# A change to a kernel

A Trainium2 kernel in Tile. Each change is traced through the code before it is run; then its result is given, and at the end why.

## The inputs

From the reference program:

~~~python
D_MODEL = 1024
BATCH = 1
SEQ = 512
DEPTH = 1
CONV_WIDTH = D_MODEL // 2
CONV_KERNEL = 31
N_HEADS = 8
HEAD_DIM = 64
ATT_WIDTH = N_HEADS * HEAD_DIM
N_BRANCH = 2
D_FF = -(-8 * D_MODEL // (3 * 256)) * 256
IN_COLS = 2 * CONV_WIDTH + 3 * ATT_WIDTH + N_BRANCH * D_MODEL
Q_BLOCK = 128
EPS = 1e-6
FOX_HEADS = 8
FOX_WIDTH = FOX_HEADS * HEAD_DIM
DIFF_HEADS = 4
DIFF_QK_DIM = 64
DIFF_V_DIM = 2 * DIFF_QK_DIM
DIFF_WIDTH = DIFF_HEADS * DIFF_V_DIM
MIX_WIDTH = FOX_WIDTH + DIFF_WIDTH
D_FF_2 = ((8 * D_MODEL + 767) // 768) * 256
BLOCK_Q = 128
NEG_INF = -1e30
SPLIT_SIZES = (
    FOX_WIDTH,
    FOX_WIDTH,
    FOX_WIDTH,
    FOX_HEADS,
    2 * DIFF_HEADS * DIFF_QK_DIM,
    2 * DIFF_HEADS * DIFF_QK_DIM,
    DIFF_WIDTH,
)
IN_WIDTH = sum(SPLIT_SIZES)
_drawn_inputs = setup_inputs
def setup_inputs(seed=0):
    out = dict(first_inputs(seed))
    for name, value in second_inputs(seed + 1).items():
        if name != "x":
            out[name + "_2"] = value
    return out
def setup_inputs(seed=0):
    import zlib
    import numpy as np
    out = dict(_drawn_inputs(seed))
    spreads = {}
    factors = {'pre_mix_g': 4.247,
     'post_mix_g': 4.002,
     'pre_ffn_g': 4.256,
     'post_ffn_g': 5.415,
     'conv_b': 4.513,
     'conv_ln_g': 7.31,
     'conv_ln_b': 7.859,
     'mix_norm_g_2': 4.346,
     'lambda_q1_2': 200.0,
     'lambda_k1_2': 4.554,
     'lambda_q2_2': 84.72,
     'lambda_k2_2': 23.272,
     'diff_norm_g_2': 24.225,
     'ffn_norm_g_2': 5.349,
     'final_norm_g_2': 23.182}
    for name, (base, spread) in spreads.items():
        noise = np.random.default_rng([zlib.crc32(name.encode()), seed]).standard_normal(out[name].shape)
        drawn = base * np.exp(spread * noise) if base else spread * noise
        out[name] = __import__('jax').numpy.asarray(drawn.astype(out[name].dtype))
    for name, factor in factors.items():
        out[name] = (out[name] * factor).astype(out[name].dtype)
    return out
~~~

## The kernel

This version passes the check below.

~~~python
from contextlib import ExitStack
import numpy as np
import concourse.bass as bass
import concourse.tile as tile
from concourse import mybir
from concourse.act_sets import SETS
F32 = mybir.dt.float32
FR = mybir.dt.float32r
BF = mybir.dt.bfloat16
AF = mybir.ActivationFunctionType
ALU = mybir.AluOpType
AX = mybir.AxisListType
D, S, H, HD = 1024, 512, 8, 64
P, HALF = 128, 256
KC = D // P
FC = 2816 // P
TAPS = 31
EPS = 1e-6
NEG = -1e30
FLT_MAX = 3.4028234e38
SET_ID = {s.name: i for i, s in enumerate(SETS)}
ACT_SET = {
    AF.Exp: SET_ID["natural_log_exp_and_others"],
    AF.Ln: SET_ID["natural_log_exp_and_others"],
    AF.Sigmoid: SET_ID["sigmoid_and_others"],
    AF.Silu: SET_ID["silu_and_others"],
}
VEC = {}
def _vec_layout():
    o = 0
    for name, n in [
        ("ada_b", 48), ("pre_mix_g", 8), ("post_mix_g", 8), ("pre_ffn_g", 8), ("post_ffn_g", 8),
        ("conv_b", 4), ("conv_ln_g", 4), ("conv_ln_b", 4), ("conv_w", 4 * TAPS),
        ("mix_norm_g_2", 8), ("ffn_norm_g_2", 8), ("final_norm_g_2", 8), ("diff_norm_g_2", 1), ("b_forget_2", 1),
    ]:
        VEC[name] = o
        o += n
    return o
NVEC = _vec_layout()
CONST = {}
def _const_layout():
    o = 0
    for name, n in [
        ("ident", 128), ("negtri", 128), ("mask_strict", 128), ("mask_causal", 128),
        ("alibi_l", 512), ("alibi_r", 2048), ("rows", 4), ("heads", 8), ("triones", 512),
    ]:
        CONST[name] = (o, n)
        o += n
    return o
NCONST = _const_layout()
def shape_constants():
    c = np.zeros((P, NCONST), np.float32)
    def put(name, a):
        o, n = CONST[name]
        c[: a.shape[0], o:o + n] = a
    i = np.arange(P)
    put("ident", np.eye(P, dtype=np.float32))
    put("negtri", np.where(i[:, None] >= i[None, :], -1.0, 0.0))
    put("mask_strict", np.where(i[:, None] < i[None, :], 0.0, NEG))
    put("mask_causal", np.where(i[None, :] <= i[:, None], 0.0, NEG))
    t = np.arange(S)
    put("alibi_l", np.stack([t, np.ones(S)]))
    r = np.zeros((2, 4, S))
    for h in range(4):
        slope = 2.0 ** (-2.0 * (h + 1))
        r[0, h] = -slope
        r[1, h] = slope * t
    put("alibi_r", r.reshape(2, 4 * S))
    put("rows", np.tile(np.eye(4), (8, 1)))
    put("heads", np.repeat(np.eye(8), 4, axis=0))
    put("triones", np.concatenate([(i[:, None] <= i[None, :]).astype(np.float32), np.ones((P, S - P))], 1))
    return c
RAW = 4
BUFS = {"w": 12, "h": 16, "o": 16, "s": 12, "c": 34, "g": 2}
BANKS = {"z": 3, "t": 2, "a": 1, "p": 2}
ALL_BANKS = "zzzttapp"
class Kernel:
    def __init__(self, tc, ctx, a):
        self.tc, self.nc, self.a = tc, tc.nc, a
        self.const = ctx.enter_context(tc.tile_pool(name="const", bufs=1))
        self.rawp = ctx.enter_context(tc.tile_pool(name="raw", bufs=RAW))
        self.slots = ctx.enter_context(tc.tile_pool(name="slots", bufs=1))
        self.small = ctx.enter_context(tc.tile_pool(name="small", bufs=16))
        self.psum = ctx.enter_context(tc.tile_pool(name="psum", bufs=1, space=bass.MemoryType.PSUM))
        self.set = self.load = None
        self.in_set = []
        self.n = 0
    def slot(self, tag="s", w=S, dtype=F32, name="s"):
        self.n += 1
        return self.slots.tile([P, w], dtype, name=f"{name}{self.n}", tag=tag, bufs=BUFS[tag], padded_shape=[P, S])
    def pair(self, tag, w=S, name="p"):
        return self.slot(tag, w, FR, name + "h"), self.slot(tag, w, FR, name + "l")
    def bank(self, tag="p", name="b"):
        self.n += 1
        return self.psum.tile([P, S], F32, name=f"{name}{self.n}", tag=tag, bufs=BANKS[tag])
    def tiny(self, name="t"):
        self.n += 1
        return self.small.tile([P, 4], F32, name=f"{name}{self.n}", tag="t")
    def col(self, name, n=KC):
        return self.const.tile([P, n], F32, name=name)
    def act(self, out, in_, func, **kw):
        want = ACT_SET.get(func)
        if want is None:
            return self.nc.scalar.activation(out=out, in_=in_, func=func, **kw)
        if want != self.set:
            load = self.nc.scalar.add_instruction(mybir.InstLoadActFuncSet(
                name=self.nc.get_next_instruction_name(), engine=mybir.EngineType.Activation, ins=[], outs=[],
                act_func_set_id=want))
            for name in self.in_set:
                self.after(load, name)
            self.set, self.load, self.in_set = want, load, [load.ins.name]
        ins = self.nc.scalar.activation(out=out, in_=in_, func=func, **kw)
        self.after(ins, self.load.ins.name)
        self.in_set.append(ins.ins.name)
        return ins
    def after(self, ins, name):
        self.tc.add_manual_dep(ins.ins, name, mybir.DependencyInfo(
            mybir.DependencyClass.NoSync, mybir.DependencyReason.DATA), reason="order of activation tables")
    def stt(self, out, in0, scalar, in1, op0, op1, eng=None):
        (eng or self.nc.vector).scalar_tensor_tensor(out=out, in0=in0, scalar=scalar, in1=in1, op0=op0, op1=op1)
    def mm(self, out, lhsT, rhs, start=False, stop=False):
        self.nc.tensor.matmul(out, lhsT=lhsT, rhs=rhs, start=start, stop=stop, skip_group_check=True)
    def mm3(self, out, a, b, start=False, stop=False):
        self.mm(out, a[0], b[0], start=start)
        self.mm(out, a[0], b[1])
        self.mm(out, a[1], b[0], stop=stop)
    def split(self, hi, lo, src, eng=None):
        self.nc.scalar.copy(out=hi, in_=src)
        (eng or self.nc.vector).tensor_sub(out=lo, in0=src, in1=hi.bitcast(F32))
    def stream(self, items):
        self.items = items
        self.raw, self.units = {}, {}
        self.next_dma = self.next_item = self.got = self.made = 0
    def prefetch(self):
        while self.next_dma < len(self.items) and self.next_dma < self.next_item + RAW:
            i = self.next_dma
            ap = self.items[i][1]
            t = self.rawp.tile([P, ap.shape[-1]], F32, name=f"raw{i}", tag="raw", padded_shape=[P, 1024])
            self.nc.sync.dma_start(out=t, in_=ap)
            self.raw[i] = t
            self.next_dma += 1
    def ready(self, n):
        while self.made < n and self.next_item < len(self.items):
            self.prefetch()
            i = self.next_item
            t = self.raw.pop(i)
            tag, _, f = self.items[i]
            if f is None:
                tiles = []
                for o in range(0, t.shape[-1], S):
                    w = min(S, t.shape[-1] - o)
                    hl = self.pair(tag, w, "w")
                    self.split(hl[0], hl[1], t[:, o:o + w], self.nc.gpsimd if self.made < KC else None)
                    tiles.append(hl)
                self.units[self.made] = tiles
                self.made += 1
            else:
                f(t)
            self.next_item += 1
            self.prefetch()
    def get(self, ahead=0):
        i = self.got
        self.got += 1
        self.ready(i + 1 + ahead)
        return self.units.pop(i)
    @staticmethod
    def blk(unit, c, w=P):
        hi, lo = unit[c * w // S]
        o = c * w % S
        return hi[:, o:o + w], lo[:, o:o + w]
    def rs(self, ss, n, width, tag="s"):
        r = self.slot(tag, width, name="r")
        self.act(r, ss, AF.Ln, scale=1.0 / n, bias=self.eps)
        self.act(r, r, AF.Exp, scale=-0.5)
        return r
    def colsum(self, acc, w, bank="t"):
        hi, lo = self.pair("s", w, "sum")
        self.nc.vector.tensor_copy(out=hi, in_=acc)
        self.nc.vector.tensor_sub(out=lo, in0=acc, in1=hi.bitcast(F32))
        ps = self.bank(bank, "ss")
        self.mm(ps[:, :w], self.ones, hi, start=True)
        self.mm(ps[:, :w], self.ones, lo, stop=True)
        return ps[:, :w]
    def sumsq(self, srcs, w=S):
        acc = None
        for src in srcs:
            sq = self.slot(name="sq")
            if isinstance(src, tuple):
                n = w // len(src)
                for e, part in enumerate(src):
                    self.act(sq[:, e * n:(e + 1) * n], part, AF.Square)
            else:
                self.act(sq[:, :w], src, AF.Square)
            if acc is None:
                acc = sq
            else:
                self.nc.vector.tensor_add(out=acc[:, :w], in0=acc[:, :w], in1=sq[:, :w])
        return acc
    def chain(self, half, y, gp, gs, sh, h, out=None):
        nc, x = self.nc, self.x
        sl = slice(half * HALF, half * HALF + HALF)
        part = lambda t, o: t[o // 2][:, o % 2 * HALF:o % 2 * HALF + HALF]
        if gp is not None:
            y0 = self.slot(name="y0")
            nc.scalar.copy(out=y0, in_=y[0])
            src = [y0] + y[1:]
            acc = self.sumsq(src)
            nc.vector.tensor_add(out=acc[:, :HALF], in0=acc[:, :HALF], in1=acc[:, HALF:])
            r = self.rs(self.colsum(acc[:, :HALF], HALF, "zt"[half]), D, HALF)
            for o in range(KC):
                t = self.slot(w=HALF, name="t")
                self.stt(t, part(src, o), gp[:, o:o + 1], r, ALU.mult, ALU.mult)
                nc.gpsimd.tensor_add(out=x[o][:, sl], in0=x[o][:, sl], in1=t)
        else:
            for o in range(KC):
                nc.vector.tensor_add(out=x[o][:, sl], in0=x[o][:, sl], in1=part(y, o))
        acc = self.sumsq([(x[2 * b][:, sl], x[2 * b + 1][:, sl]) for b in range(4)])
        nc.vector.tensor_add(out=acc[:, :HALF], in0=acc[:, :HALF], in1=acc[:, HALF:])
        r = self.rs(self.colsum(acc[:, :HALF], HALF, "zt"[half]), D, HALF)
        for o in range(KC):
            t = self.slot(w=HALF, name="t")
            self.stt(t, x[o][:, sl], gs[:, o:o + 1], r, ALU.mult, ALU.mult)
            if out is not None:
                nc.sync.dma_start(out=out[o][:, sl], in_=t)
                continue
            hh, hl = h[o][0][:, sl], h[o][1][:, sl]
            if sh is not None:
                self.act(hh, t, AF.Identity, bias=sh[:, o:o + 1])
                self.stt(hl, t, sh[:, o:o + 1], hh.bitcast(F32), ALU.add, ALU.subtract)
            else:
                self.split(hh, hl, t)
    def tile_product(self, h, tag="p"):
        u = self.get()
        ps = self.bank(tag, "pp")
        for c in range(KC):
            self.mm3(ps, self.blk(u, c), h[c], start=c == 0, stop=c == KC - 1)
        return ps
    def half_products(self, units, ps, h, half):
        sl = slice(half * HALF, half * HALF + HALF)
        for j, u in enumerate(units):
            for c in range(KC):
                self.mm3(ps[:, j * HALF:j * HALF + HALF], self.blk(u, c), (h[c][0][:, sl], h[c][1][:, sl]),
                         start=c == 0 and j == 0, stop=c == KC - 1 and j == 1)
    def token_product(self, h):
        ps = [self.bank(t, "tv") for t in "zzzt"]
        for c in range(KC):
            if c % 2 == 0:
                u = self.get()
            for b in range(4):
                ts = slice(b * P, b * P + P)
                self.mm3(ps[b], (h[c][0][:, ts], h[c][1][:, ts]), u[c % 2], start=c == 0, stop=c == KC - 1)
        return ps
    def stacked(self, ps):
        out = []
        for b in range(4):
            two = []
            for e in range(2):
                t = self.slot("c", dtype=FR, name="v")
                v = t.rearrange("p (h e d) -> p h e d", e=2, d=HD)
                src = ps[b][:, e * HALF:e * HALF + HALF].rearrange("p (h d) -> p h d", d=HD)
                self.split(v[:, :, 0, :], v[:, :, 1, :], src)
                two.append(t)
            out.append(two)
        return out
    def residual_product(self, nk, xs, last, args):
        tags = list(ALL_BANKS)
        ya = [self.bank(t, "ya") for t in tags[:4]]
        yb = None
        held = {}
        def half(y, k, hf):
            sl = slice(hf * HALF, hf * HALF + HALF)
            for o in range(KC):
                self.mm3(y[o // 2][:, o % 2 * HALF:o % 2 * HALF + HALF], self.blk(held[k], o),
                         (xs[k][0][:, sl], xs[k][1][:, sl]), start=k == 0 and o % 2 == 0, stop=k == nk - 1 and o % 2 == 1)
        def second(k):
            nonlocal yb
            if yb is None:
                yb = [self.bank(t, "yb") for t in tags[4:]]
            half(yb, k, 1)
            held[k] = xs[k] = None
        for k in range(nk):
            held[k] = self.get()
            half(ya, k, 0)
            if k < nk - last:
                second(k)
        self.chain(0, ya, *args)
        for k in range(nk - last, nk):
            second(k)
        return lambda: self.chain(1, yb, *args)
    def ffn_evac(self, g, gate, up, sl):
        s = self.slot(w=sl.stop - sl.start, name="sg")
        self.act(s, gate, AF.Silu)
        self.nc.vector.tensor_mul(out=s, in0=s, in1=up)
        self.split(g[0][:, sl], g[1][:, sl], s)
    def ffn(self, h, norms):
        first = 4
        new_g = lambda j: self.pair("o" if j < 8 else "c", name="g")
        units = [[self.get(), self.get()] for _ in range(first)]
        g = []
        for hf, tags in enumerate(("zzzt", "tapz")):
            if hf:
                norms()
            sl = slice(hf * HALF, hf * HALF + HALF)
            ps = [self.bank(t, "fh") for t in tags]
            for j in range(first):
                self.half_products(units[j], ps[j], h, hf)
            todo = [(j, ps[j], sl) for j in range(first)] if not hf else todo + [(j, ps[j], sl) for j in range(first)]
        g = [new_g(j) for j in range(first)]
        for j, b, sl in todo:
            self.ffn_evac(g[j], b[:, :HALF], b[:, HALF:], sl)
        ps = todo = None
        units = None
        for j in range(first, FC):
            gate, up = self.tile_product(h, "p"), self.tile_product(h, "z")
            g.append(new_g(j))
            self.ffn_evac(g[j], gate, up, slice(0, S))
        return g
    def kconst(self, name, dtype=None):
        o, n = CONST[name]
        t = self.const.tile([P, n], F32, name="f_" + name) if dtype is None else self.slot(w=n, name="f_" + name)
        self.nc.scalar.dma_start(out=t, in_=self.a["consts"][:, o:o + n])
        if dtype is None:
            return t
        r = self.const.tile([P, n], dtype, name="k_" + name)
        self.nc.vector.tensor_copy(out=r, in_=t)
        return r
    def query_key(self, h, qd, kd, p):
        qd[p], kd[p] = self.pair("c", name="q"), self.pair("c", name="k")
        self.query_key_evac(self.tile_product(h), self.tile_product(h), qd[p], kd[p], slice(0, S))
    def query_key_evac(self, q_ps, k_ps, q, k, sl):
        self.act(q[0][:, sl], q_ps, AF.Copy, scale=0.125)
        self.stt(q[1][:, sl], q_ps, 0.125, q[0][:, sl].bitcast(F32), ALU.mult, ALU.subtract)
        self.split(k[0][:, sl], k[1][:, sl], k_ps)
    def run(self):
        nc, a = self.nc, self.a
        vec = self.const.tile([P, NVEC], F32, name="vec")
        V = self.V = lambda name, i=0, n=1: vec[:, VEC[name] + i:VEC[name] + i + n]
        mods = self.col("mods", 48)
        self.eps = self.col("eps", 1)
        nc.vector.memset(self.eps, EPS)
        x = self.x = [self.slot("c", name="x") for _ in range(KC)]
        for c in range(KC):
            nc.sync.dma_start(out=x[c], in_=a["x_t"][c])
        cb = [self.slot("c", name="cb") for _ in range(2)]
        for e in range(2):
            nc.scalar.dma_start(out=cb[e], in_=a["c"][:, e * S:e * S + S].to_broadcast([P, S]))
        nc.scalar.dma_start(out=vec, in_=a["vec"])
        fill = self.slot(w=P, name="fill")
        self.ones = self.const.tile([P, P], FR, name="ones")
        self.negones = self.const.tile([P, P], FR, name="negones")
        nc.vector.memset(fill, 1.0)
        nc.vector.tensor_copy(out=self.ones, in_=fill)
        nc.vector.tensor_scalar(out=self.negones, in0=fill, scalar1=-1.0, scalar2=None, op0=ALU.mult)
        def ada(j):
            def f(t):
                for e in range(2):
                    nc.vector.tensor_tensor_reduce(
                        out=t[:, e * S:e * S + S], in0=t[:, e * S:e * S + S], in1=cb[e], scale=1.0,
                        scalar=mods[:, j:j + 1] if e else V("ada_b", j), op0=ALU.mult, op1=ALU.add, accum_out=mods[:, j:j + 1])
            return None, a["ada_t"][j], f
        def w(name, js, tags="w"):
            return [(tags[min(n, len(tags) - 1)], a[name][j], None) for n, j in enumerate(js)]
        items = []
        for k in range(KC):
            items += [ada(8 + k), ada(k)] + w("w_u", [k])
        items += w("w_qk", [0, 4]) + w("w_v", range(4))
        later = []
        for n in range(H):
            if n % 2 and n < 7:
                later += w("w_qk", [(n + 1) // 2, 4 + (n + 1) // 2])
            later += w("w_g", [2 * n, 2 * n + 1])
        later += w("w_co", range(4)) + w("w_ao", range(4))
        mods_left = list(range(16, 24)) + list(range(32, 40)) + list(range(24, 32))
        for n, it in enumerate(later):
            items += [it]
            if n % 5 != 4 and mods_left:
                items += [ada(mods_left.pop(0))]
        assert not mods_left
        items += w("w_o", range(8), "wwwccccc")
        items += w("w_fi", range(8), "wwwccccc")
        for j in range(8):
            items += w("w_fi", [8 + j]) + [ada(40 + j)]
        items += w("w_fi", range(16, 2 * FC))
        items += w("w_fo", range(FC - 8)) + w("w_fo", range(FC - 8, FC), "wwwooooc")
        items += w("w_fqk", [0, 4, 1, 5, 2, 6], "wwwccc")
        items += [("w", a["w_flog"], None)] + w("w_fv", range(4)) + w("w_fqk", [3, 7])
        items += w("w_dqk", [0, 4]) + w("w_dv", range(4))
        for p in range(1, 4):
            items += w("w_dqk", [p, 4 + p])
        items += w("w_out_f", range(4)) + w("w_out_d", range(4), "wwwc")
        items += w("w_fi2", range(8), "wwwccccc") + w("w_fi2", range(8, 2 * FC))
        items += w("w_fo2", range(FC - 8)) + w("w_fo2", range(FC - 8, FC), "wwwooooc")
        self.stream(items)
        self.prefetch()
        for e in range(2):
            self.act(cb[e], cb[e], AF.Silu)
        r = self.rs(self.colsum(self.sumsq(x), S), D, S, "c")
        gs1 = self.col("gs1")
        h = []
        ps = [self.bank(t, "u") for t in ALL_BANKS]
        for k in range(KC):
            u = self.get()
            nc.vector.tensor_scalar(out=gs1[:, k:k + 1], in0=mods[:, 8 + k:9 + k], scalar1=1.0,
                                    scalar2=V("pre_mix_g", k), op0=ALU.add, op1=ALU.mult)
            t = self.slot(name="t")
            hh, hl = self.pair("h", name="h")
            self.stt(t, x[k], gs1[:, k:k + 1], r, ALU.mult, ALU.mult)
            self.act(hh, t, AF.Identity, bias=mods[:, k:k + 1])
            self.stt(hl, t, mods[:, k:k + 1], hh.bitcast(F32), ALU.add, ALU.subtract)
            h.append((hh, hl))
            for o in (0, 4, 1, 5, 2, 6, 3, 7):
                self.mm3(ps[o], self.blk(u, o), h[k], start=k == 0, stop=k == KC - 1)
        x = self.x = r = None
        ug = []
        for j in range(4):
            ug.append(self.slot("c", name="u"))
            self.act(ug[j], ps[4 + j], AF.Sigmoid)
            nc.vector.tensor_mul(out=ug[j], in0=ug[j], in1=ps[j])
        ps = None
        self.ident = self.kconst("ident")
        self.ident_b = self.const.tile([P, P], BF, name="ident_b")
        nc.vector.tensor_copy(out=self.ident_b, in_=self.ident)
        self.negtri = self.kconst("negtri", FR)
        self.mask_strict = self.kconst("mask_strict", BF)
        self.mask_causal = self.kconst("mask_causal", BF)
        y = [self.slot("c", name="y") for _ in range(4)]
        qd, kd = {}, {}
        self.query_key(h, qd, kd, 0)
        vs = self.stacked(self.token_product(h))
        self.conv_pool(ug, y)
        att, gate = [], []
        todo = self.stick_logits(qd[0], kd[0], 0)
        for hd in range(H):
            p = hd // 2
            z, todo = todo, None
            sp = self.stick_keep(z)
            if hd + 1 < H:
                n = hd + 1
                if hd % 2 and hd < 7:
                    self.query_key(h, qd, kd, n // 2)
                todo = self.stick_logits(qd[n // 2], kd[n // 2], n)
            if hd % 2 == 0:
                both = self.slot(name="att")
            self.head_sum(self.stick_weights(z, sp), vs, hd, both)
            if hd % 2:
                att.append(self.pair("o", name="att"))
                self.split(att[p][0], att[p][1], both)
                qd.pop(p), kd.pop(p)
            for j in range(2):
                ps = self.tile_product(h)
                gate.append(self.slot("c", name="gate"))
                nc.scalar.copy(out=gate[-1], in_=ps)
            if hd == 2:
                self.conv_vector(ug, y)
        vs = ug = None
        conv = self.conv_norm(y)
        y = None
        for j in range(16):
            self.act(gate[j], gate[j], AF.Sigmoid)
        for j in range(8):
            if j % 2 == 0:
                u = self.get()
            ps = self.bank(name="yc")
            for c in range(4):
                self.mm3(ps, self.blk(u, j % 2 * 4 + c), conv[c], start=c == 0, stop=c == 3)
            nc.vector.tensor_mul(out=gate[j], in0=gate[j], in1=ps)
        conv = None
        x = self.x = [self.slot("c", name="x") for _ in range(KC)]
        for c in range(KC):
            self.after(nc.scalar.dma_start(out=x[c], in_=a["x_t"][c]), self.load.ins.name)
        merged = []
        for j in range(8):
            if j % 2 == 0:
                u = self.get()
            ps = self.bank(name="ya")
            for c in range(4):
                self.mm3(ps, self.blk(u, j % 2 * 4 + c), att[c], start=c == 0, stop=c == 3)
            t = gate[8 + j]
            nc.vector.tensor_mul(out=t, in0=t, in1=ps)
            nc.vector.tensor_add(out=t, in0=t, in1=gate[j])
            merged.append(self.pair("o" if j < 4 else "c", name="m"))
            self.split(merged[j][0], merged[j][1], t)
        att = gate = None
        gp1, gs2, gp2 = self.col("gp1"), self.col("gs2"), self.col("gp2")
        nc.vector.tensor_mul(out=gp1, in0=mods[:, 16:24], in1=V("post_mix_g", 0, 8))
        self.stt(gs2, mods[:, 32:40], 1.0, V("pre_ffn_g", 0, 8), ALU.add, ALU.mult)
        new_h = lambda: [self.pair("h", name="h") for _ in range(KC)]
        h = new_h()
        norms = self.residual_product(KC, merged, 8, (gp1, gs2, mods[:, 24:32], h))
        g = self.ffn(h, norms)
        cb = None
        nc.vector.tensor_mul(out=gp2, in0=mods[:, 40:48], in1=V("post_ffn_g", 0, 8))
        h = new_h()
        norms = self.residual_product(FC, g, 8, (gp2, V("mix_norm_g_2", 0, 8), None, h))
        units = [[self.get(), self.get()] for _ in range(3)]
        for p in range(3):
            qd[p], kd[p] = self.pair("c", name="q"), self.pair("c", name="k")
        for hf, tags in enumerate(("zzz", "tap")):
            if hf:
                norms()
            sl = slice(hf * HALF, hf * HALF + HALF)
            ps = [self.bank(t, "qk") for t in tags]
            for p in range(3):
                self.half_products(units[p], ps[p], h, hf)
            for p in range(3):
                self.query_key_evac(ps[p][:, :HALF], ps[p][:, HALF:], qd[p], kd[p], sl)
        ps = None
        units = None
        rows = self.forget_rows(h)
        vs = self.stacked(self.token_product(h))
        fox = []
        todo = self.fox_logits(qd, kd, rows, 0)
        for hd in range(H):
            e, rc = self.softmax(todo)
            self.scaled(e, rc)
            todo = None
            if hd == 3:
                self.query_key(h, qd, kd, 3)
            if hd + 1 < H:
                todo = self.fox_logits(qd, kd, rows, hd + 1)
            if hd % 2 == 0:
                both = self.slot(name="fox")
            self.head_sum(self.transposed(e), vs, hd, both)
            if hd % 2:
                fox.append(self.pair("o", name="fox"))
                self.split(fox[hd // 2][0], fox[hd // 2][1], both)
                qd.pop(hd // 2), kd.pop(hd // 2)
        vs = rows = None
        self.query_key(h, qd, kd, 0)
        dv = [self.pair("c", name="dv") for _ in range(4)]
        for b, ps in enumerate(self.token_product(h)):
            self.split(dv[b][0], dv[b][1], ps)
        self.diff_start()
        diff = []
        for p in range(4):
            if p:
                self.query_key(h, qd, kd, p)
            diff.append(self.diff(qd.pop(p), kd.pop(p), dv, p))
        dv = None
        x = self.x
        for j in range(8):
            if j % 2 == 0:
                u = self.get()
            ps = self.bank(name="yf")
            for c in range(4):
                self.mm3(ps, self.blk(u, j % 2 * 4 + c), fox[c], start=c == 0, stop=c == 3)
            nc.vector.tensor_add(out=x[j], in0=x[j], in1=ps)
        fox = None
        h = new_h()
        norms = self.residual_product(4, diff, 4, (None, V("ffn_norm_g_2", 0, 8), None, h))
        g = self.ffn(h, norms)
        self.residual_product(FC, g, 8, (None, V("final_norm_g_2", 0, 8), None, None, a["out"]))()
    def conv_tap(self, u, y, c, k):
        nc, V = self.nc, self.V
        w, d = V("conv_w", c * TAPS + k), TAPS - 1 - k
        if d == 0:
            nc.vector.tensor_scalar(out=y[c], in0=u[c], scalar1=w, scalar2=V("conv_b", c), op0=ALU.mult, op1=ALU.add)
        else:
            self.stt(y[c][:, d:], u[c][:, :S - d], w, y[c][:, d:], ALU.mult, ALU.add)
    def conv_vector(self, u, y):
        for k in range(TAPS - 1, -1, -1):
            for c in (0, 1):
                self.conv_tap(u, y, c, k)
    def conv_pool(self, u, y):
        nc, V = self.nc, self.V
        for k in range(TAPS - 1, -1, -1):
            d = TAPS - 1 - k
            for c in (2, 3):
                w = V("conv_w", c * TAPS + k)
                if d == 0:
                    nc.gpsimd.tensor_scalar(out=y[c], in0=u[c], scalar1=w, scalar2=V("conv_b", c), op0=ALU.mult, op1=ALU.add)
                else:
                    t = self.slot("g", name="g")
                    nc.gpsimd.tensor_scalar(out=t[:, d:], in0=u[c][:, :S - d], scalar1=w, scalar2=None, op0=ALU.mult)
                    nc.gpsimd.tensor_add(out=y[c][:, d:], in0=y[c][:, d:], in1=t[:, d:])
    def conv_norm(self, y):
        nc, V = self.nc, self.V
        acc = self.slot(name="acc")
        nc.vector.tensor_add(out=acc, in0=y[0], in1=y[1])
        nc.vector.tensor_add(out=acc, in0=acc, in1=y[2])
        nc.vector.tensor_add(out=acc, in0=acc, in1=y[3])
        mean = self.slot(name="mean")
        nc.scalar.mul(out=mean, in_=self.colsum(acc, S, "p"), mul=1.0 / (4 * P))
        for c in range(4):
            nc.vector.tensor_sub(out=y[c], in0=y[c], in1=mean)
        r = self.rs(self.colsum(self.sumsq(y), S, "p"), 4 * P, S)
        out = []
        for c in range(4):
            nc.vector.tensor_mul(out=y[c], in0=y[c], in1=r)
            self.act(y[c], y[c], AF.Silu, scale=V("conv_ln_g", c), bias=V("conv_ln_b", c))
        for c in range(4):
            out.append(self.pair("o", name="co"))
            self.split(out[c][0], out[c][1], y[c])
        return out
    T_AT = {0: (0, 0), 1: (1, 0), 3: (1, 384), 2: (2, 0)}
    T_W = (512, 512, 256)
    Q_AT = {3: (0, 0), 2: (1, 0), 0: (1, 384), 1: (2, 0)}
    def head_sum(self, at, vs, hd, dst):
        nc = self.nc
        ps = self.bank("a", "av")
        for i in (0, 1, 3, 2):
            b, o = self.T_AT[i]
            w = S - P * i
            v = vs[i][hd // 4][:, hd % 4 * P:hd % 4 * P + P]
            self.mm(ps[:, i * P:], v, at[b][0][:, o:o + w], start=i == 0)
            self.mm(ps[:, i * P:], v, at[b][1][:, o:o + w], stop=i == 2)
        rows = slice(64 * (hd % 2), 64 * (hd % 2) + 64)
        nc.scalar.copy(out=dst[rows], in_=ps[HD:])
        nc.vector.tensor_add(out=dst[rows], in0=dst[rows], in1=ps[:HD])
    def stick_logits(self, q, k, hd):
        rows = slice(64 * (hd % 2), 64 * (hd % 2) + 64)
        z = [self.bank(t) for t in ("zzz", "ttz")[hd % 2]]
        seen = set()
        for i in (0, 1, 3, 2):
            b, o = self.T_AT[i]
            ks = slice(i * P, i * P + P)
            self.mm3(z[b][:, o:o + S - P * i], (k[0][rows, ks], k[1][rows, ks]), (q[0][rows, i * P:], q[1][rows, i * P:]),
                     start=b not in seen)
            seen.add(b)
            self.mm(z[b][:, o:o + P], self.ident_b, self.mask_strict, stop=True)
        return z
    def stick_keep(self, z):
        sp = []
        for b in range(3):
            w = self.T_W[b]
            t = self.slot(w=w, name="e")
            self.act(t, z[b][:, :w], AF.Abs)
            self.act(t, t, AF.Exp, scale=-1.0)
            self.act(t, t, AF.Ln, bias=1.0)
            self.stt(t, z[b][:, :w], 0.0, t, ALU.max, ALU.add)
            sp.append(self.pair("s", w, "sp"))
            self.split(sp[b][0], sp[b][1], t)
        return sp
    def stick_weights(self, z, sp):
        for i in (0, 1, 3, 2):
            b, o = self.T_AT[i]
            for j in range(i, 4):
                bj, oj = self.T_AT[j]
                w = S - P * j
                oi = o + P * (j - i)
                for part in sp[bj]:
                    self.mm(z[b][:, oi:oi + w], self.negtri if j == i else self.negones, part[:, oj:oj + w], stop=True)
        ah = []
        for b in range(3):
            w = self.T_W[b]
            t = self.slot(w=w, name="e")
            self.act(t, z[b][:, :w], AF.Exp)
            ah.append(self.pair("s", w, "a"))
            self.split(ah[b][0], ah[b][1], t)
        return ah
    def forget_rows(self, h):
        nc, V = self.nc, self.V
        u = self.get()
        ps = self.bank("p", "fl")
        for c in range(KC):
            self.mm3(ps[:32, :], self.blk(u, c, 32), h[c], start=c == 0, stop=c == KC - 1)
        z, e = self.slot(name="fz"), self.slot(name="fe")
        self.act(z[:32], ps[:32], AF.Identity, bias=V("b_forget_2")[:32])
        self.act(e[:32], z[:32], AF.Abs)
        self.act(e[:32], e[:32], AF.Exp, scale=-1.0)
        self.act(e[:32], e[:32], AF.Ln, bias=1.0)
        self.stt(z[:32], z[:32], 0.0, e[:32], ALU.min, ALU.subtract)
        tri, tri_r = self.slot(name="tri"), self.slot(dtype=FR, name="trir")
        o, n = CONST["triones"]
        nc.sync.dma_start(out=tri, in_=self.a["consts"][:, o:o + n])
        nc.vector.tensor_copy(out=tri_r, in_=tri)
        tp = self.bank("p", "ft")
        for j in range(4):
            nc.tensor.transpose(tp[:, 32 * j:32 * j + 32], z[:32, j * P:j * P + P], self.ident[:32, :32])
        f = self.pair("s", P, "ft")
        self.split(f[0], f[1], tp[:, :P])
        cp = self.bank("p", "fc")
        for j in range(4):
            for e_ in range(2):
                self.mm(cp[:32, j * P:], f[e_][:, 32 * j:32 * j + 32], tri_r[:, :S - j * P], start=j == 0 and e_ == 0, stop=True)
        ch, cl = self.pair("s", name="ch")
        self.split(ch[:32], cl[:32], cp[:32])
        rows, heads, sel = self.col("rowsel", 4), self.col("headsel", 8), self.col("rowsel2", 4)
        for t, nm in ((rows, "rows"), (heads, "heads")):
            o, n = CONST[nm]
            nc.sync.dma_start(out=t, in_=self.a["consts"][:, o:o + n])
        nc.vector.tensor_add(out=sel[:, 0:1], in0=rows[:, 2:3], in1=rows[:, 3:4])
        nc.vector.tensor_add(out=sel[:, 1:2], in0=rows[:, 0:1], in1=rows[:, 1:2])
        nc.vector.tensor_scalar(out=sel[:, 2:4], in0=rows[:, 2:4], scalar1=-1.0, scalar2=None, op0=ALU.mult)
        L, R = self.slot("c", name="L"), self.slot("c", dtype=FR, name="R")
        hi, lo = ch[:32].bitcast(F32), cl[:32].bitcast(F32)
        for dst, a_, b_, c_ in ((L, rows[:32, 0:1], rows[:32, 1:2], sel[:32, 0:1]), (R, sel[:32, 2:3], sel[:32, 3:4], sel[:32, 1:2])):
            t = self.slot(name="rt")
            nc.vector.tensor_scalar(out=t[:32], in0=lo, scalar1=b_, scalar2=c_, op0=ALU.mult, op1=ALU.add)
            self.stt(dst[:32], hi, a_, t[:32], ALU.mult, ALU.add)
        return L, R, heads
    def logits(self, q, k, rows, bias):
        z = [self.bank("z") for _ in range(3)]
        seen = set()
        for i in (3, 2, 0, 1):
            b, o = self.Q_AT[i]
            w = P * (i + 1)
            dst = z[b][:, o:o + w]
            ts = slice(i * P, i * P + P)
            self.mm3(dst, (q[0][rows, ts], q[1][rows, ts]), (k[0][rows, :w], k[1][rows, :w]), start=b not in seen)
            seen.add(b)
            self.mm(dst, bias[0][:, ts], bias[1][:, :w])
            self.mm(z[b][:, o + i * P:o + w], self.ident_b, self.mask_causal, stop=True)
        return z
    def softmax(self, z):
        nc = self.nc
        nm, rs, rc = self.tiny("nm"), self.tiny("rs"), self.tiny("rc")
        e = [self.slot(w=w, name="e") for w in self.T_W]
        for i in (3, 2, 0, 1):
            b, o = self.Q_AT[i]
            w = P * (i + 1)
            nc.vector.reduce_max(out=nm[:, i:i + 1], in_=z[b][:, o:o + w], axis=AX.X, negate=True)
            self.act(e[b][:, o:o + w], z[b][:, o:o + w], AF.Exp, bias=nm[:, i:i + 1], accum_out=rs[:, i:i + 1])
        nc.vector.reciprocal(out=rc, in_=rs)
        return e, rc
    def transposed(self, e):
        out = []
        for bt, js in enumerate(((0,), (1, 3), (2,))):
            tp = self.bank("t", "tp")
            for j in js:
                ot = self.T_AT[j][1]
                for i in range(j, 4):
                    b, o = self.Q_AT[i]
                    self.nc.tensor.transpose(tp[:, ot + P * (i - j):ot + P * (i - j) + P], e[b][:, o + j * P:o + j * P + P], self.ident)
            w = self.T_W[bt]
            out.append(self.pair("s", w, "pt"))
            self.split(out[bt][0], out[bt][1], tp[:, :w])
        return out
    def fox_logits(self, qd, kd, frows, hd):
        L, R, heads = frows
        Lh = self.slot(dtype=FR, name="Lh")
        self.nc.vector.tensor_scalar(out=Lh[:32], in0=L[:32], scalar1=heads[:32, hd:hd + 1], scalar2=None, op0=ALU.mult)
        rows = slice(64 * (hd % 2), 64 * (hd % 2) + 64)
        return self.logits(qd[hd // 2], kd[hd // 2], rows, (Lh[:32], R[:32]))
    def scaled(self, e, c):
        for i in (3, 2, 0, 1):
            b, o = self.Q_AT[i]
            cs = slice(o, o + P * (i + 1))
            self.nc.vector.tensor_scalar(out=e[b][:, cs], in0=e[b][:, cs], scalar1=c[:, i:i + 1], scalar2=None, op0=ALU.mult)
    def diff_start(self):
        nc, V, a = self.nc, self.V, self.a
        lamv = self.slot(w=256, name="lamv")
        nc.sync.dma_start(out=lamv, in_=a["lam"].to_broadcast([P, 256]))
        lam = self.lam = self.col("lam", 4)
        for e in range(2):
            q = lamv[:, 128 * e:128 * e + 64]
            nc.vector.tensor_tensor_reduce(out=q, in0=q, in1=lamv[:, 128 * e + 64:128 * e + 128], scale=1.0, scalar=0.0,
                                           op0=ALU.mult, op1=ALU.add, accum_out=lam[:, e:e + 1])
        self.act(lam[:, 0:2], lam[:, 0:2], AF.Exp)
        lam_init = 0.8 - 0.6
        nc.vector.tensor_sub(out=lam[:, 2:3], in0=lam[:, 0:1], in1=lam[:, 1:2])
        nc.vector.tensor_scalar(out=lam[:, 2:3], in0=lam[:, 2:3], scalar1=lam_init, scalar2=None, op0=ALU.add)
        nc.vector.tensor_scalar(out=lam[:, 3:4], in0=V("diff_norm_g_2"), scalar1=1.0 - lam_init, scalar2=None, op0=ALU.mult)
        self.alibi_l = self.const.tile([P, S], FR, name="alibi_l")
        t = self.slot(name="al")
        o, n = CONST["alibi_l"]
        nc.sync.dma_start(out=t[:2], in_=a["consts"][:2, o:o + n])
        nc.vector.tensor_copy(out=self.alibi_l[:2], in_=t[:2])
    def diff(self, q, k, dv, hd):
        nc, a, lam = self.nc, self.a, self.lam
        t, ar = self.slot(name="ar"), self.slot(dtype=FR, name="arr")
        o, _ = CONST["alibi_r"]
        nc.sync.dma_start(out=t[:2], in_=a["consts"][:2, o + hd * S:o + hd * S + S])
        nc.vector.tensor_copy(out=ar[:2], in_=t[:2])
        es = [self.softmax(self.logits(q, k, slice(64 * m, 64 * m + 64), (self.alibi_l[:2], ar[:2]))) for m in range(2)]
        (e1, r1), (e2, r2) = es
        es = None
        s2 = self.tiny("s2")
        nc.vector.tensor_scalar(out=s2, in0=r2, scalar1=lam[:, 2:3], scalar2=None, op0=ALU.mult)
        for i in (3, 2, 0, 1):
            b, o = self.Q_AT[i]
            cs = slice(o, o + P * (i + 1))
            nc.vector.tensor_scalar(out=e2[b][:, cs], in0=e2[b][:, cs], scalar1=s2[:, i:i + 1], scalar2=None, op0=ALU.mult)
            self.stt(e1[b][:, cs], e1[b][:, cs], r1[:, i:i + 1], e2[b][:, cs], ALU.mult, ALU.subtract)
        e2 = None
        pt = self.transposed(e1)
        e1 = None
        ps = self.bank("a", "av")
        for j in (0, 1, 3, 2):
            b, o = self.T_AT[j]
            w = S - P * j
            vc = slice(hd * P, hd * P + P)
            self.mm3(ps[:, j * P:], (dv[j][0][:, vc], dv[j][1][:, vc]), (pt[b][0][:, o:o + w], pt[b][1][:, o:o + w]),
                     start=j == 0, stop=j == 2)
        pt = None
        t = self.slot(name="cl")
        nc.vector.tensor_scalar(out=t, in0=ps, scalar1=1e20, scalar2=-1e20, op0=ALU.min, op1=ALU.max)
        self.act(t, t, AF.Square, scale=1.0 / 64)
        ss = self.colsum(t, S)
        m, big, ok = self.slot(name="ms"), self.slot(name="mb"), self.slot(name="ok")
        thr, per, top = FLT_MAX / 4096, 4096.0 / P, 2.0 ** 60
        nc.vector.tensor_scalar(out=m, in0=ss, scalar1=top / per, scalar2=None, op0=ALU.min)
        nc.vector.tensor_scalar(out=big, in0=ss, scalar1=top / per, scalar2=thr, op0=ALU.max, op1=ALU.min)
        nc.vector.tensor_scalar(out=ok, in0=ss, scalar1=thr, scalar2=None, op0=ALU.is_lt)
        self.act(m, m, AF.Ln, scale=per, bias=self.eps)
        self.act(big, big, AF.Ln, scale=per / top)
        nc.vector.tensor_add(out=m, in0=m, in1=big)
        self.act(m, m, AF.Exp, scale=-0.5)
        nc.vector.tensor_mul(out=m, in0=m, in1=ok)
        self.stt(t, ps, lam[:, 3:4], m, ALU.mult, ALU.mult)
        out = self.pair("o", name="diff")
        self.split(out[0], out[1], t)
        return out
def chunks(w):
    return np.ascontiguousarray(w.reshape(w.shape[0] // P, P, w.shape[1]))
def tiles(w, per=1):
    k, n = w.shape
    t = w.reshape(k // P, P, n // (P * per), per, P).transpose(2, 1, 3, 0, 4)
    return np.ascontiguousarray(t.reshape(n // (P * per), P, per * k))
def chunk_pairs(w):
    k, n = w.shape
    return np.ascontiguousarray(w.reshape(k // (2 * P), 2, P, n).transpose(0, 2, 1, 3).reshape(k // (2 * P), P, 2 * n))
def interleaved(a, b):
    return np.ascontiguousarray(np.stack([tiles(a), tiles(b)], 1).reshape(-1, P, a.shape[0]))
def device_inputs(i):
    i = {k: np.asarray(v) for k, v in i.items()}
    vec = np.zeros((P, NVEC), np.float32)
    def put(name, v, n):
        vec[: v.shape[0], VEC[name]:VEC[name] + n] = v
    def cols(v):
        return v.reshape(-1, P).T
    for name in ("ada_b", "pre_mix_g", "post_mix_g", "pre_ffn_g", "post_ffn_g", "conv_b", "conv_ln_g", "conv_ln_b",
                 "mix_norm_g_2", "ffn_norm_g_2", "diff_norm_g_2"):
        v = cols(i[name][0])
        put(name, v, v.shape[1])
    put("final_norm_g_2", cols(i["final_norm_g_2"]), 8)
    cw = i["conv_w"][0]
    put("conv_w", cw.T.reshape(4, P, TAPS).transpose(1, 0, 2).reshape(P, 4 * TAPS), 4 * TAPS)
    put("b_forget_2", np.repeat(i["b_forget_2"][0], 4)[:, None], 1)
    w_in, w2 = i["w_in"][0], i["w_in_2"][0]
    ff = i["w_ffn_in"][0]
    fl = np.repeat(w2[:, 1536:1544], 4, axis=1)
    return {
        "x_t": chunks(i["x"][0].T),
        "c": i["c"],
        "vec": vec,
        "consts": shape_constants(),
        "lam": np.concatenate([i[f"lambda_{n}_2"] for n in ("q1", "k1", "q2", "k2")], 1),
        "ada_t": np.ascontiguousarray(i["ada_w"][0].T.reshape(48, P, D)),
        "w_u": chunks(w_in[:, :1024]),
        "w_qk": tiles(w_in[:, 1024:2048]),
        "w_v": chunk_pairs(w_in[:, 2048:2560]),
        "w_g": tiles(w_in[:, 2560:]),
        "w_co": tiles(i["w_conv_out"][0], 2),
        "w_ao": tiles(i["w_att_out"][0], 2),
        "w_o": chunks(i["w_o"][0]),
        "w_fi": interleaved(ff[:, :2816], ff[:, 2816:]),
        "w_fo": chunks(i["w_ffn_out"][0]),
        "w_fqk": tiles(w2[:, :1024]),
        "w_flog": np.ascontiguousarray(fl.reshape(KC, P, 32).transpose(1, 0, 2).reshape(P, KC * 32)),
        "w_fv": chunk_pairs(w2[:, 1024:1536]),
        "w_dqk": tiles(w2[:, 1544:2568]),
        "w_dv": chunk_pairs(w2[:, 2568:]),
        "w_out_f": tiles(i["w_out_2"][0][:512], 2),
        "w_out_d": chunks(i["w_out_2"][0][512:]),
        "w_fi2": interleaved(i["w_gate_2"][0], i["w_up_2"][0]),
        "w_fo2": chunks(i["w_down_2"][0]),
    }
def kernel(**inputs):
    import concourse.bacc as bacc
    from concourse.bass_utils import run_bass_kernel_spmd
    arrays = device_inputs(inputs)
    nc = bacc.Bacc("TRN2", target_bir_lowering=False, num_devices=1)
    aps = {n: nc.dram_tensor("in_" + n, v.shape, F32, kind="ExternalInput").ap() for n, v in arrays.items()}
    aps["out"] = nc.dram_tensor("out_t", (KC, P, S), F32, kind="ExternalOutput").ap()
    with tile.TileContext(nc) as tc, ExitStack() as ctx:
        Kernel(tc, ctx, aps).run()
    r = run_bass_kernel_spmd(nc, [{"in_" + n: v for n, v in arrays.items()}], core_ids=[0])
    out = r.results[0]["out_t"]
    return np.ascontiguousarray(out.reshape(D, S).T).reshape(1, S, D)
~~~

## The check

Each version is built for the chip and then run in the instruction-level simulator with its race detector on. The run must end, and the outputs must be finite and agree with the reference within bounds. A version can fail by a data race, a semaphore race, a deadlock, NaN or inf, wrong values, a read of memory that it has not written, or a refusal by the build. The simulator fills memory that was never written with NaN and refuses most reads of bytes that still belong to an earlier tile. Tile gives a tile its slot at its first write; tiles of one tag take their slots in the order in which the code first writes them, while other ready work may be reordered; a deadlock over slots is found when the kernel is built. The race detector takes semaphore waits and drains, with what follows from them, as order. Queue order serves between TensorE's matmuls and transposes, except in the row-tile case below; on another engine it does not order a compute instruction's write after an earlier compute instruction's read, whatever the distance. It also counts as data races, when nothing orders them, two engines on one PSUM bank and 32-partition quadrant, reads included; two matmuls from different row tiles of one tiling mode into one bank and quadrant; and two Pool instructions in which different Q7 cores both read or both write the same 16 partitions, the cores being counted from each operand's start partition. A wait on an engine's compute instruction covers its earlier compute instructions. Most reads of SBUF or PSUM bytes last written under another tensor's name are refused, padding included.

## Change 1, to the kernel above

~~~diff
--- before.py
+++ after.py
@@ -71,7 +71,7 @@
     put("triones", np.concatenate([(i[:, None] <= i[None, :]).astype(np.float32), np.ones((P, S - P))], 1))
     return c
 RAW = 4
-BUFS = {"w": 12, "h": 16, "o": 16, "s": 12, "c": 34, "g": 2}
+BUFS = {"w": 12, "h": 16, "o": 16, "s": 12, "c": 24, "g": 2, "u": 8, "b": 2}
 BANKS = {"z": 3, "t": 2, "a": 1, "p": 2}
 ALL_BANKS = "zzzttapp"
 class Kernel:
@@ -341,7 +341,7 @@
         x = self.x = [self.slot("c", name="x") for _ in range(KC)]
         for c in range(KC):
             nc.sync.dma_start(out=x[c], in_=a["x_t"][c])
-        cb = [self.slot("c", name="cb") for _ in range(2)]
+        cb = [self.slot("b", name="cb") for _ in range(2)]
         for e in range(2):
             nc.scalar.dma_start(out=cb[e], in_=a["c"][:, e * S:e * S + S].to_broadcast([P, S]))
         nc.scalar.dma_start(out=vec, in_=a["vec"])
@@ -413,7 +413,7 @@
         x = self.x = r = None
         ug = []
         for j in range(4):
-            ug.append(self.slot("c", name="u"))
+            ug.append(self.slot("u", name="u"))
             self.act(ug[j], ps[4 + j], AF.Sigmoid)
             nc.vector.tensor_mul(out=ug[j], in0=ug[j], in1=ps[j])
         ps = None
@@ -423,7 +423,7 @@
         self.negtri = self.kconst("negtri", FR)
         self.mask_strict = self.kconst("mask_strict", BF)
         self.mask_causal = self.kconst("mask_causal", BF)
-        y = [self.slot("c", name="y") for _ in range(4)]
+        y = [self.slot("u", name="y") for _ in range(4)]
         qd, kd = {}, {}
         self.query_key(h, qd, kd, 0)
         vs = self.stacked(self.token_product(h))
~~~

### Trace

1. Hunks in order.
   - `BUFS`: tag `c` goes from 34 to 24 slots; tags `u` (8) and `b` (2) are added. Each slot is [128, 512] fp32, 2 KiB per partition.
   - `cb`: two tiles move from `c` to `b`.
   - `ug`: four tiles move from `c` to `u`.
   - `y`: four tiles move from `c` to `u`.
   - No bank, semaphore, shape or index changes.

2. Space. Before: 12+16+16+12+34+2 = 92 slots. After: 12+16+16+12+24+2+8+2 = 92 slots. The bytes are equal, and `slot` looks up `BUFS[tag]`, so the new keys resolve.

3. Do the new tags hold their tiles? `b` holds two `cb` in two slots. `u` holds `ug` 0..3, then `y` 0..3: eight tiles in eight slots, with nothing else using the tag. Both close. The cost is that those ten slots are never available to `c` later.

4. Is 24 enough in the first attention? A slot is counted from first write to last access.
   - Start: `x` 8 and `r` 1, nine in all.
   - hd=3: `vs` 8, gates 6, two q/k sets 8: 22.
   - hd=5: `vs` 8, gates 10, two sets 8: 26. The p=2 set is last read by `stick_logits` for head 5, issued in trip 4, and needs no new `c` tile. It frees, leaving 22.
   - hd=7: `vs` 8 and gates 16: exactly 24.
   - The reloaded `x` takes the eight slots of `vs`, again 24.
   - `merged` 4..7 take slots of gates finished at j=0..3. This phase moves on.

5. Does `w_o` with tags `"wwwccccc"` fit? Each 1024-wide unit takes four slots, so five units take 20; with `x` 8 and `merged` 8 that is 36. Units 3 and 4 fit. `second(3)` writes `yb` banks that chain 0 does not use, so that ready work can run early and release unit 3. The old code needed 38 of 34 here by the same count, so early running is already relied upon.

6. The first `ffn`: `x` 8 and units 3..6 16 make 24. Unit 7 waits for unit 3, released by the j=1 products of both halves. Those need chain 1, whose `t` bank comes from `yb[0]` after `y0` is copied; unit 7 is not needed. For `g`, pairs 8..15 fill 16 slots. Pairs 16..21 wait with six `sg` tiles in `s` (12 slots) and their banks read out, while the residual product consumes g[8] onward. This closes too.

7. The q/k products after the FFN: `x` 8, `w_fqk` units 3..5 12, then `qd`/`kd` 0..2 12, a total of 32. The first set fits (24). The rest wait for the second-half products on `t`, `a`, `p`, which need none of the held `z` banks. The units then free, leaving `x` 8 and q/k 12: 20.

8. Next, `forget_rows` writes `L, R = self.slot("c", name="L"), self.slot("c", dtype=FR, name="R")`: 22. Then `vs = self.stacked(self.token_product(h))` wants eight more: 30 against 24. Can anything free a slot?
   - Two free slots take both tiles of `vs[0]`, releasing the first `z` bank of `"zzzt"`. Now 24 of 24.
   - The tiles for b=1, 2 and 3 wait. Their splits are the only readers of those banks, so two `z` banks and one `t` bank stay held.
   - `x` is still to be read by `nc.vector.tensor_add(out=x[j], in0=x[j], in1=ps)` after the fox heads, so its eight stay.
   - `L` and `R` are read by every `fox_logits`, up to head 7.
   - `qd[0]`, `kd[0]` free only after `fox_logits` for heads 0 and 1.

9. Can `fox_logits` run early, as in step 5? `z = [self.bank("z") for _ in range(3)]` needs three `z` banks of `BANKS["z"]` = 3. One is free. The query blocks in the other two banks cannot be written, so head 0 does not finish reading `kd[0]` and `qd[0]`; head 1 stands behind it in tag order. The circle is: `vs[1]` waits for a `c` slot, the slot waits for the q/k set, the set waits for logits, the logits wait for `z` banks, and the banks wait for `vs[1]` and `vs[2]`. Letting `vs` precede `L` and `R` gives four slots at 20, hence two blocks, and one `z` bank is still stuck.

10. Old count at this point: 8+12+2+8 = 30 of 34, and 34 with the fourth q/k set at hd==3. The dead `cb`, `ug` and `y` slots served these tiles; now they idle in `b` and `u`.

11. Weighing: no unwritten read or new unordered access appears, and step 8's shortage holds on every schedule. The forecast is a slot deadlock found at build, at the evacuation of the fox values.

Verdict before the run: it deadlocks (chance of passing: 4 in 100).

### Result

The version deadlocked.

~~~text
DeadlockException: Deadlock detected!
Tile v1291_7984 (needed by I-7985, InstTensorCopy from kernel.py::128) is waiting for a slot of tag 'c' of pool 'slots' (bufs=24); all of that tag's slots are held by L1265_7830, R1266_7831, kh1203_7324, kh1207_7328, kh1211_7332, kl1204_7325, kl1208_7329, kl1212_7333, qh1201_7322, qh1205_7326, qh1209_7330, ql1202_7323, ql1206_7327, ql1210_7331, v1289_7978, v1290_7981, x572_2985, x573_2986, x574_2987, x575_2988, x576_2989, x577_2990, x578_2991, x579_2992.
Tile b1309_8049 (needed by I-8056, InstMatmult from kernel.py::122) is waiting for a slot of tag 'z' of pool 'psum' (bufs=3); all of that tag's slots are held by b1308_8048, tv1270_7839, tv1271_7840.
Tile pp1491_8754 (needed by I-8755, InstMatmult from kernel.py::122) is waiting for a slot of tag 'p' of pool 'psum' (bufs=2); all of that tag's slots are held by pp1379_8306, pp1384_8341.
Tile wh1513_8864 (needed by I-8866, InstTensorCopy from kernel.py::128) is waiting for a slot of tag 'w' of pool 'slots' (bufs=12); all of that tag's slots are held by wh1487_8744, wh1489_8748, wh1492_8779, wh1494_8783, wh1509_8830, wh1511_8834, wl1488_8745, wl1490_8749, wl1493_8780, wl1495_8784, wl1510_8831, wl1512_8835.
Tile raw186_8872 (needed by I-8873, InstDMACopy from kernel.py::139) is waiting for a slot of tag 'raw' of pool 'raw' (bufs=4); all of that tag's slots are held by raw182_8339, raw183_8752, raw184_8787, raw185_8838.
If the tiles on a line above must be live at the same time, raise bufs= for their tag or give some of them another tag.
  line 866, in kernel: with tile.TileContext(nc) as tc, ExitStack() as ctx:
~~~

## Trying a fix

Steps 8 to 10 found it. The 24 holders of `c` are the eight `x`, `L1265`, `R1266`, twelve q/k tiles, `v1289` and `v1290`; `v1291` waits. `tv1270` and `tv1271` keep two `z` banks, so `b1309` blocks the logits that would release q/k. The idle `u` slots can carry all eight values.

~~~diff
--- before.py
+++ after.py
@@ -251,10 +251,10 @@
                 self.mm3(ps[b], (h[c][0][:, ts], h[c][1][:, ts]), u[c % 2], start=c == 0, stop=c == KC - 1)
         return ps
-    def stacked(self, ps):
+    def stacked(self, ps, tag="c"):
         out = []
         for b in range(4):
             two = []
             for e in range(2):
-                t = self.slot("c", dtype=FR, name="v")
+                t = self.slot(tag, dtype=FR, name="v")
                 v = t.rearrange("p (h e d) -> p h e d", e=2, d=HD)
                 src = ps[b][:, e * HALF:e * HALF + HALF].rearrange("p (h d) -> p h d", d=HD)
@@ -508,5 +508,5 @@
         units = None
         rows = self.forget_rows(h)
-        vs = self.stacked(self.token_product(h))
+        vs = self.stacked(self.token_product(h), "u")
         fox = []
         todo = self.fox_logits(qd, kd, rows, 0)
~~~

`ug` and `y` end before the second block, so eight values fit `u`, and `c` peaks at 22 in the fox phase. The difference phase needs `x` 8, `dv` 8 and two q/k sets 8: exactly 24. The second `ffn` repeats the first one's counts, with its early second-half products. Total space stays at 92 slots. The remaining risk is a circle in those tight later phases, which the first deadlock hid. Chance of passing: 88 in 100.

The patched version passed the check.

The run confirms that eight fox values in `u` close the circle, and that no later deadlock was hidden; the patched version was not run on a chip. The patch cures the fault. In `u` the fox values wait only for the last uses of `ug` and `y`, which stand in the first block. The forecast's "exactly 24" is a peak, not a need: `query_key` for p stands after `diff` for p-1, so one q/k set, `x` and `dv` need 20.

## Why change 1 failed

The rule, from the message: tiles of one tag that must be live together cannot exceed its `bufs`. Here `x`, the q/k sets, `L`, `R` and `vs` want 30 slots of `c`. Before the change 30 of 34 fitted, because the slots of dead `ug`, `y` and `cb` came back to `c`.

On a chip. The build stops while the instructions are being ordered, so no program exists and nothing reaches a chip.

The trace in hindsight. Step 8 decided it, and its count of 24 holds. Step 9 is right that two `z` banks stay held, but false in "head 0 does not finish reading". By the name counter (`v1289` to `v1296`, `Lh`, three banks, six `softmax` tiles, `Lh`), `b1308` is head 1's first bank. Head 0's three had passed through the one free slot in turn, since `softmax` reads each bank out. Head 1's exponentials come after `both` in tag `s`, and `both` waits for the rest of `vs`, so head 1 is the one that stops.

Step 10 is false in "34 with the fourth q/k set at hd==3". Set 0's last reader is head 1's logits, issued in trip 0, and set 1's is head 3's, issued in trip 2. With sets 2 and 3 live the count is 8+2+8+8 = 26, or 30 if set 1 lingers. With `vs` in `u`, the patched version leaves 18 or 22 of 24 there.

The first stop lay at the fox values, which fits the closing of steps 4 to 7, and the patched version built to the end.

To carry over. When slots move from a shared tag to private ones, an equal byte total proves nothing: recount the live tiles of the shrunk tag in every phase that uses it. Include tiles whose release depends on PSUM banks held by the waiting evacuation.
